# A change to a kernel

A Trainium2 kernel in Tile for eight cores. Each change is traced through the code before it is run; then its result is given, and at the end why.

## The inputs

From the reference program:

~~~python
D_MODEL = 1024
BATCH = 1
SEQ = 512
DEPTH = 1
SSD_D_INNER = 1024
SSD_HEAD_DIM = 64
SSD_HEADS = SSD_D_INNER // SSD_HEAD_DIM
SSD_GROUPS = 2
SSD_STATE = 128
SSD_CONV = 4
SSD_CHUNK = 128
SSD_CONV_DIM = SSD_D_INNER + 2 * SSD_GROUPS * SSD_STATE
ATTN_HEAD_DIM = 128
ATTN_HEADS_PER_GROUP = 4
DILATED_GROUPS = ((128, 1), (512, 4), (2048, 16))
ATTN_HEADS = ATTN_HEADS_PER_GROUP * len(DILATED_GROUPS)
ATTN_WIDTH = ATTN_HEADS * ATTN_HEAD_DIM
ATTN_OUT_WIDTH = ATTN_HEADS_PER_GROUP * ATTN_HEAD_DIM
POOL_WINDOWS = (2, 4, 8, 16)
POOL_WIDTH = 1024
POOL_GROUP_WIDTH = POOL_WIDTH // len(POOL_WINDOWS)
N_BRANCHES = 3
D_FF = 4 * D_MODEL
EPS = 1e-6
IN_SIZES = (SSD_D_INNER, SSD_CONV_DIM, SSD_HEADS, ATTN_WIDTH, ATTN_WIDTH, ATTN_WIDTH, POOL_WIDTH, N_BRANCHES * D_MODEL)
IN_WIDTH = SSD_D_INNER + SSD_CONV_DIM + SSD_HEADS + 3 * ATTN_WIDTH + POOL_WIDTH + N_BRANCHES * D_MODEL
kernel_name = "hybrid_ssd_dilattn_pool_gated"
_drawn_inputs = setup_float32
def setup_float32(seed: int = 0) -> dict:
    key = jax.random.key(0)
    ks = jax.random.split(key, 24)
    n = jax.random.normal
    L, D = DEPTH, D_MODEL
    u01 = jax.random.uniform(ks[9], (L, SSD_HEADS))
    dt0 = jnp.exp(u01 * (math.log(0.1) - math.log(0.001)) + math.log(0.001))
    return {
        "x": n(ks[0], (BATCH, SEQ, D), jnp.float32),
        "c": n(ks[1], (BATCH, D), jnp.float32),
        "w_ada": n(ks[2], (L, D, 6 * D)) * D ** -0.5,
        "b_ada": n(ks[3], (L, 6 * D)) * 0.01,
        "norm1_w": 1.0 + 0.05 * n(ks[4], (L, D)),
        "norm2_w": 1.0 + 0.05 * n(ks[5], (L, D)),
        "w_in": n(ks[6], (L, D, IN_WIDTH)) * D ** -0.5,
        "conv_w": n(ks[7], (L, SSD_CONV, SSD_CONV_DIM)) * SSD_CONV ** -0.5,
        "conv_b": n(ks[8], (L, SSD_CONV_DIM)) * 0.01,
        "dt_bias": dt0 + jnp.log(-jnp.expm1(-dt0)),
        "a_log": jnp.log(jax.random.uniform(ks[10], (L, SSD_HEADS), minval=1.0, maxval=16.0)),
        "d_skip": 1.0 + 0.05 * n(ks[11], (L, SSD_HEADS)),
        "ssd_norm_w": 1.0 + 0.05 * n(ks[12], (L, SSD_D_INNER)),
        "w_ssd_out": n(ks[13], (L, SSD_D_INNER, D)) * SSD_D_INNER ** -0.5,
        "q_norm_w": 1.0 + 0.05 * n(ks[14], (L, ATTN_HEAD_DIM)),
        "k_norm_w": 1.0 + 0.05 * n(ks[15], (L, ATTN_HEAD_DIM)),
        "w_attn_out": n(ks[16], (L, ATTN_OUT_WIDTH, D)) * ATTN_OUT_WIDTH ** -0.5,
        "w_pool_mix": n(ks[17], (L, len(POOL_WINDOWS), POOL_GROUP_WIDTH, POOL_GROUP_WIDTH)) * POOL_GROUP_WIDTH ** -0.5,
        "pool_scale": 1.0 + 0.05 * n(ks[18], (L, POOL_WIDTH)),
        "w_pool_out": n(ks[19], (L, POOL_WIDTH, D)) * POOL_WIDTH ** -0.5,
        "w_out": n(ks[20], (L, D, D)) * D ** -0.5,
        "w_ff1": n(ks[21], (L, D, D_FF)) * D ** -0.5,
        "w_ff2": n(ks[22], (L, D_FF, D)) * D_FF ** -0.5,
    }
def setup_float32(seed=0):
    import zlib
    import numpy as np
    out = dict(_drawn_inputs(seed))
    spreads = {}
    factors = {'b_ada': 3.101,
     'conv_b': 8.0,
     'd_skip': 7.707,
     'ssd_norm_w': 3.972,
     'q_norm_w': 8.0,
     'k_norm_w': 8.0,
     'pool_scale': 3.813}
    for name, (base, spread) in spreads.items():
        noise = np.random.default_rng([zlib.crc32(name.encode()), seed]).standard_normal(out[name].shape)
        drawn = base * np.exp(spread * noise) if base else spread * noise
        out[name] = __import__('jax').numpy.asarray(drawn.astype(out[name].dtype))
    for name, factor in factors.items():
        out[name] = (out[name] * factor).astype(out[name].dtype)
    return out
def setup_inputs():
    return {k: jnp.asarray(v).astype(jnp.bfloat16) for k, v in setup_float32(0).items()}
~~~

## The kernel

This version passes the check below.

~~~python
import math
import ml_dtypes
import numpy as np
import concourse.bass as bass
from concourse import mybir
BF = mybir.dt.bfloat16
F32 = mybir.dt.float32
A = mybir.AluOpType
AF = mybir.ActivationFunctionType
AX = mybir.AxisListType
RG = [list(range(8))]
EPS = 1e-6
NEG = -1e30
DBG = None
def input_shard_spec():
    return {"w_pool_out": (None, None, ("core_a", "core_b", "hbm"))}
def _slopes(n):
    def pow2(k):
        start = 2.0 ** (-8.0 / k)
        return [start ** (i + 1) for i in range(k)]
    c = 2 ** math.floor(math.log2(n))
    s = pow2(n) if c == n else pow2(c) + pow2(2 * c)[0::2][: n - c]
    return np.sort(np.asarray(s, np.float32))[::-1].copy()
def _attn_dist():
    out = np.full((8, 128, 1280), NEG, np.float32)
    a = np.arange(128)[:, None]
    b = np.arange(128)[None, :]
    for r in range(8):
        p = r % 2
        for r2 in range(2):
            for q in range(2):
                for rho in range(2):
                    d = (4 * a + 2 * r2 + p) - (4 * b + 2 * rho + q)
                    c0 = r2 * 512 + (q * 2 + rho) * 128
                    out[r, :, c0:c0 + 128] = np.where((d >= 0) & (d <= 128), -d, NEG)
        d = 4 * (a - b)
        out[r, :, 1024:1152] = np.where(d >= 0, -d, NEG)
        out[r, :, 1152:1280] = np.where((d >= 0) & ((a - b) % 4 == 0), -d, NEG)
    return out.astype(ml_dtypes.bfloat16)
def _pool_band():
    out = np.zeros((8, 128, 272), np.float32)
    s = np.arange(128)[:, None]
    t = np.arange(128)[None, :]
    for r in range(8):
        w = 2 ** (r // 2 + 1)
        inw = (s <= t) & (s > t - w)
        cnt = np.minimum(t + 1, w)
        out[r, :, 0:128] = inw / cnt - (s == t)
        out[r, :, 128:256] = inw / w - (s == t)
        t16 = np.arange(16)[None, :]
        out[r, :, 256:272] = ((s - 128) > t16 - w) / w
    return out.astype(ml_dtypes.bfloat16)
def kernel(tc, ins, outs):
    nc = tc.nc
    PE, DVE, ACT, POOL, SP = nc.tensor, nc.vector, nc.scalar, nc.gpsimd, nc.sync
    def dbg(name, ap):
        if DBG is not None and name in DBG:
            d = nc.dram_tensor(name, list(ap.shape), ap.dtype)
            SP.dma_start(d[:], ap)
    ident_np = np.eye(128, dtype=np.float32)
    sidx = np.arange(128)
    tri_np = (sidx[:, None] <= sidx[None, :]).astype(np.float32)
    cf = nc.inline_tensor(np.ascontiguousarray(np.concatenate([tri_np, ident_np], 1)), name="cf32")
    cb = nc.inline_tensor(np.ascontiguousarray(np.concatenate(
        [ident_np, np.where(tri_np > 0, 0.0, NEG)], 1).astype(ml_dtypes.bfloat16)), name="cbf16")
    sel_np = np.zeros((24, 12, 128), np.float32)
    for j in range(8):
        sel_np[[j, j + 8, j + 16], j] = 1.0
    for j in range(4):
        sel_np[[j, j + 4], 8 + j] = 1.0
    csel = nc.inline_tensor(np.ascontiguousarray(sel_np.reshape(24, -1).astype(ml_dtypes.bfloat16)), name="csel")
    cdist = nc.inline_tensor(_attn_dist(), name="cdist")
    cslope = nc.inline_tensor(np.ascontiguousarray(_slopes(12).reshape(3, 4).T[np.arange(8) // 2]), name="cslope")
    cband = nc.inline_tensor(_pool_band(), name="cband")
    pid = nc.partition_id()
    g = pid // 4
    hi = pid // 2
    par = pid % 2
    bcs = hi % 2
    def dep(a, b, sync=True):
        cls = mybir.DependencyClass.Sync if sync else mybir.DependencyClass.NoSync
        tc.add_manual_dep(a.ins, b.ins.name, mybir.DependencyInfo(cls, mybir.DependencyReason.DATA), reason="order")
    with tc.sbuf_pool(name="sb", bufs=1) as sb, \
            tc.psum_pool(name="ps", bufs=6) as ps, tc.psum_pool(name="ps2", bufs=1) as ps2, \
            nc.allow_non_contiguous_dma(reason="small"), nc.allow_low_precision(reason="bf16"), \
            tc.manual_schedule(engines={mybir.EngineType.PE, mybir.EngineType.DVE, mybir.EngineType.Activation}):
        def pst(dtype=F32, n=512):
            return ps.tile([128, n], dtype, name="pst", tag="pst")
        c_sb = sb.tile([128, 8], BF, name="c_sb")
        SP.dma_start(c_sb[:], ins["c"][0].rearrange("(p k) -> p k", p=128))
        rowsA = sb.tile([56, 128], BF, name="rowsA")
        cb_sb = sb.tile([128, 256], BF, name="cb_sb")
        ACT.dma_start(cb_sb[:], cb[:])
        identb = cb_sb[:, 0:128]
        maskneg = cb_sb[:, 128:256]
        x_sb = sb.tile([128, 4, 1024], BF, name="x_sb", tag="t_x")
        xv = ins["x"][0].rearrange("(t p) d -> p t d", p=128)
        SP.dma_start(x_sb[:, 0], xv[:, 0])
        ACT.dma_start(x_sb[:, 1], xv[:, 1])
        ACT.dma_start(x_sb[:, 2], xv[:, 2])
        w_adaA = sb.tile([128, 8, 256], BF, name="w_adaA", tag="t_adaA")
        SP.dma_start(w_adaA[:], ins["w_ada"][0].rearrange("(p k) n -> p k n", p=128)[:, :, bass.ds(pid * 256, 256)])
        SP.dma_start(x_sb[:, 3], xv[:, 3])
        SP.dma_start(rowsA[0:48, :], ins["b_ada"][0].rearrange("(a b) -> a b", b=128))
        SP.dma_start(rowsA[48:56, :], ins["norm1_w"][0].rearrange("(a b) -> a b", b=128))
        wv = ins["w_in"][0].rearrange("(k p) n -> p k n", p=128)
        w4 = sb.tile([128, 4 * 1024 + 64], BF, name="w4", tag="t_w4")
        def w4s(slot):
            return w4[:, slot * 1024:(slot + 1) * 1024].rearrange("p (k n) -> p k n", k=8)
        w_dt = sb.tile([128, 8, 2], BF, name="w_dt")
        SP.dma_start(w_dt[:], wv[:, :, bass.ds(pid * 2 + 2560, 2)])
        w_bc = w4s(0)
        SP.dma_start(w_bc, wv[:, :, bass.ds(g * 128 + bcs * 256 + 2048, 128)])
        dtp_sb = sb.tile([128, 2, 2], BF, name="dtp_sb")
        SP.dma_start(dtp_sb[:, 0, :], ins["dt_bias"][0, bass.ds(pid * 2, 2)].partition_broadcast(128))
        SP.dma_start(dtp_sb[:, 1, :], ins["a_log"][0, bass.ds(pid * 2, 2)].partition_broadcast(128))
        cf_sb = sb.tile([128, 256], F32, name="cf_sb")
        SP.dma_start(cf_sb[:], cf[:])
        tri = cf_sb[:, 0:128]
        identf = cf_sb[:, 128:256]
        rowsB = sb.tile([78, 128], BF, name="rowsB")
        POOL.dma_start(rowsB[0:48, :], ins["conv_w"][0].rearrange("k (a b) -> (k a) b", b=128))
        POOL.dma_start(rowsB[48:60, :], ins["conv_b"][0].rearrange("(a b) -> a b", b=128))
        POOL.dma_start(rowsB[60:68, :], ins["norm2_w"][0].rearrange("(a b) -> a b", b=128))
        POOL.dma_start(rowsB[68:76, :], ins["ssd_norm_w"][0].rearrange("(a b) -> a b", b=128))
        POOL.dma_start(rowsB[76:77, :], ins["q_norm_w"][:, :])
        POOL.dma_start(rowsB[77:78, :], ins["k_norm_w"][:, :])
        rowsP = sb.tile([4, 256], BF, name="rowsP")
        POOL.dma_start(rowsP[:], ins["pool_scale"][0].rearrange("(a b) -> a b", b=256))
        dsk = sb.tile([128, 1], BF, name="dsk")
        for h in range(2):
            POOL.dma_start(dsk[h * 64:(h + 1) * 64, :], ins["d_skip"][0, bass.ds(pid * 2 + h, 1)].partition_broadcast(64))
        sel = sb.tile([24, 12, 128], BF, name="sel")
        SP.dma_start(sel[:], csel[:].rearrange("p (j m) -> p j m", j=12))
        dist = sb.tile([128, 1280], BF, name="dist", tag="t_mix")
        slope = sb.tile([128, 3], F32, name="slope")
        SP.dma_start(slope[:], cslope[bass.ds(pid, 1), :].squeeze(0).partition_broadcast(128))
        SP.dma_start(dist[:], cdist[bass.ds(pid, 1)].squeeze(0))
        ACT.preload_act_table_set("natural_log_exp_and_others")
        eps_sb = sb.tile([128, 1], F32, name="eps_sb")
        DVE.memset(eps_sb[:], EPS)
        nhalf = sb.tile([128, 12], F32, name="nhalf")
        DVE.memset(nhalf[:], -0.5)
        phalf = sb.tile([128, 4], F32, name="phalf")
        DVE.memset(phalf[:], 0.5)
        onesb = sb.tile([128, 1], BF, name="onesb")
        DVE.memset(onesb[:], 1.0)
        onesf = sb.tile([128, 128], F32, name="onesf")
        DVE.memset(onesf[:], 1.0)
        xw = sb.tile([128, 515], BF, name="xw")
        DVE.memset(xw[:, 0:3], 0.0)
        bcw = sb.tile([128, 2, 515], BF, name="bcw")
        DVE.memset(bcw[:, :, 0:3], 0.0)
        def gather(out, in_, pat, stream):
            with tc.collective(replica_groups=RG, shared_outs=[out], sems=1, stream=stream) as cc:
                (recv,) = cc.sems
                kw = {"rearrange": pat} if "R p S" in pat.split("->")[0] else {"repeat": pat}
                cc.remote_dma_broadcast_einops(out, in_, remote_sem=recv, **kw)
                cc.wait_inc(recv, 16, acquire=[out])
        GP = "R p f -> S p R f"
        wz = sb.tile([128, 512], BF, name="wz", tag="th", bufs=3)
        DVE.memset(wz[:], 0.0)
        wu_ps = pst()
        for _ in range(13):
            PE.matmul(wu_ps[:], lhsT=wz[:, 0:128], rhs=wz[:], start=True, stop=True)
        ce = sb.tile([128, 8], F32, name="ce")
        ACT.activation(ce[:], c_sb[:], AF.Exp, scale=-1.0)
        ss = sb.tile([128, 5], F32, name="ss")
        rs1 = sb.tile([128, 4], F32, name="rs1")
        xn = sb.tile([128, 4, 1024], BF, name="xn", tag="t_xn")
        colsA_ps = pst(BF, 1024)
        tps = [pst(BF, 1024) for _ in range(4)]
        jts = [sb.tile([128, 1024], BF, name=f"junk{t}", tag="junk", bufs=2) for t in range(2)]
        def rstd(c0, c1):
            ACT.activation(rs1[:, c0:c1], ss[:, c0:c1], AF.Ln, scale=1.0 / 1024, bias=eps_sb[:])
            ACT.activation(rs1[:, c0:c1], rs1[:, c0:c1], AF.Exp, scale=-0.5)
        DVE.scalar_tensor_tensor(jts[1][:], x_sb[:, 1], 1.0, x_sb[:, 1], op0=A.mult, op1=A.mult, accum_out=ss[:, 1:2])
        DVE.tensor_scalar(ce[:], ce[:], 1.0, None, op0=A.add)
        cr = sb.tile([128, 8], F32, name="cr")
        DVE.reciprocal(cr[:], ce[:])
        cond = sb.tile([128, 8], BF, name="cond")
        DVE.tensor_tensor(cond[:], c_sb[:], cr[:], op=A.mult)
        ACT.activation(jts[0][:], x_sb[:, 0], AF.Square, accum_out=ss[:, 0:1])
        rstd(0, 1)
        ACT.activation(jts[0][:], x_sb[:, 2], AF.Square, accum_out=ss[:, 2:3])
        rstd(1, 3)
        ACT.activation(jts[0][:, 0:512], x_sb[:, 3, 0:512], AF.Square, accum_out=ss[:, 3:4])
        colsA = sb.tile([128, 56], F32, name="colsA")
        mod_ps = pst()
        modA = sb.tile([128, 2], F32, name="modA")
        def xnorm(t, c0=0, c1=1024):
            DVE.tensor_scalar(xn[:, t, c0:c1], x_sb[:, t, c0:c1], rs1[:, t:t + 1], None, op0=A.mult)
        def xtr(t, ks):
            for k in ks:
                PE.transpose(tps[k // 2][:, (k % 2) * 512 + t * 128:(k % 2) * 512 + (t + 1) * 128],
                             xn[:, t, k * 128:(k + 1) * 128], identb)
        xnorm(0)
        xtr(0, range(8))
        PE.transpose(colsA_ps[:, 0:56], rowsA[:], identb[0:56, 0:56])
        for t in range(2):
            for k in range(8):
                PE.matmul(mod_ps[:, t:t + 1], lhsT=w_adaA[:, k, t * 128:(t + 1) * 128], rhs=cond[:, k:k + 1],
                          start=k == 0, stop=k == 7)
        xnorm(1)
        DVE.tensor_copy(colsA[:], colsA_ps[:, 0:56])
        modA_i = DVE.tensor_tensor(modA[:], mod_ps[:, 0:2], colsA[:, bass.ds(pid * 2, 2)], op=A.add)
        mods = sb.tile([128, 8, 2], F32, name="mods")
        gather(mods[:], modA[:], GP, "m")
        xtr(1, range(8))
        DVE.scalar_tensor_tensor(jts[1][:, 0:512], x_sb[:, 3, 512:1024], 1.0, x_sb[:, 3, 512:1024], op0=A.mult, op1=A.mult,
                                 accum_out=ss[:, 4:5])
        xnorm(2)
        xtr(2, range(8))
        DVE.tensor_tensor(ss[:, 3:4], ss[:, 3:4], ss[:, 4:5], op=A.add)
        rstd(3, 4)
        xnorm(3, 0, 512)
        xnorm(3, 512, 1024)
        xtr(3, range(8))
        nA = sb.tile([128, 2], F32, name="nA")
        ACT.activation(nA[:], dtp_sb[:, 1, :], AF.Exp)
        lds = []
        def ld(t, src, w=3):
            i_ = SP.dma_start(t, src)
            dep(i_, modA_i if len(lds) < w else lds[len(lds) - w])
            lds.append(i_)
        def wload(name, off, slot=None):
            if slot is None:
                t = sb.tile([128, 8, 128], BF, name=name)[:]
            else:
                t = w4s(slot)
            ld(t, wv[:, :, bass.ds(off, 128)])
            return t
        w_xs = wload("w_xs", pid * 128 + 1024, 1)
        w_qkv = sb.tile([128, 8, 9, 128], BF, name="w_qkv", tag="t_qkv")
        for j in range(9):
            ld(w_qkv[:, :, j, :], wv[:, :, bass.ds(hi * 128 + (2576 + 512 * j), 128)])
        w_z = wload("w_z", pid * 128, 2)
        w_u = wload("w_u", pid * 128 + 7184, 3)
        band = sb.tile([128, 272], BF, name="band")
        ld(band[:], cband[bass.ds(pid, 1)].squeeze(0))
        w_g = [wload(f"w_g{m}", pid * 128 + (8208 + 1024 * m)) for m in range(3)]
        w_adaB = sb.tile([128, 8, 512], BF, name="w_adaB", tag="t_adaB")
        ld(w_adaB[:], ins["w_ada"][0].rearrange("(p k) n -> p k n", p=128)[:, :, bass.ds(pid * 512 + 2048, 512)])
        w_mix = sb.tile([128, 8, 256], BF, name="w_mix", tag="t_mix")
        ld(w_mix[:], ins["w_pool_mix"][0].rearrange("g (ih p) o -> p (g ih) o", p=128))
        def oload(name, key, nk):
            t = sb.tile([128, nk, 128], BF, name=name)
            ld(t[:], ins[key][0].rearrange("(k p) n -> p k n", p=128)[:, :, bass.ds(pid * 128, 128)])
            return t
        w_po = sb.tile([128, 4, 2, 128], BF, name="w_po")
        ld(w_po[:], ins["w_pool_out"][0].rearrange("(g p o) n -> p g o n", p=128, o=2))
        w_so = oload("w_so", "w_ssd_out", 8)
        w_ao = oload("w_ao", "w_attn_out", 4)
        w_o = oload("w_o", "w_out", 8)
        w_f1 = sb.tile([128, 8, 512], BF, name="w_f1")
        f1v = ins["w_ff1"][0].rearrange("(k p) n -> p k n", p=128)
        for kk in range(2):
            ld(w_f1[:, kk * 4:kk * 4 + 4], f1v[:, kk * 4:kk * 4 + 4, bass.ds(pid * 512, 512)])
        w_f2 = sb.tile([128, 4, 1024], BF, name="w_f2")
        for jj in range(2):
            ld(w_f2[:, jj * 2:jj * 2 + 2], ins["w_ff2"][0, bass.ds(pid * 512 + jj * 256, 256), :].rearrange("(j p) n -> p j n", p=128))
        hT = sb.tile([128, 8, 512], BF, name="hT", tag="t_hT")
        al1 = sb.tile([128, 8], F32, name="al1")
        mflat = mods[:].rearrange("p r t -> p (r t)")
        DVE.scalar_tensor_tensor(al1[:], mflat[:, 8:16], 1.0, colsA[:, 48:56], op0=A.add, op1=A.mult)
        for k in range(8):
            src = tps[k // 2][:, (k % 2) * 512:(k % 2) * 512 + 512]
            if k not in (2, 4, 6):
                DVE.tensor_scalar(hT[:, k], src, al1[:, k:k + 1], mflat[:, k:k + 1], op0=A.mult, op1=A.add)
            else:
                ACT.activation(hT[:, k], src, AF.Identity, scale=al1[:, k:k + 1], bias=mflat[:, k:k + 1])
        dbg("d_hT", hT[:])
        abias = sb.tile([128, 2, 768], F32, name="abias", tag="t_ab")
        for m in (1, 2):
            for r2 in range(2):
                POOL.tensor_scalar(abias[:, r2, 384 + m * 128:512 + m * 128], dist[:, 896 + m * 128:1024 + m * 128], slope[:, m:m + 1], None,
                                   op0=A.mult)
        POOL.tensor_scalar(abias[:, 0, 0:512], dist[:, 0:512], slope[:, 0:1], None, op0=A.mult)
        cols_ps = pst(BF, 1024)
        PE.transpose(cols_ps[:, 0:78], rowsB[:], identb[0:78, 0:78])
        for o in range(2):
            PE.transpose(cols_ps[:, 78 + 4 * o:82 + 4 * o], rowsP[:, o:256:2], identb[0:4, 0:4])
        payb = sb.tile([128, 256], BF, name="payb")
        bc_ps = pst()
        for k in range(8):
            PE.matmul(bc_ps[:, 0:256], lhsT=w_bc[:, k],
                      rhs=hT[:, k, bass.ds(par, 256, step=2)].rearrange("p (a r) -> p r a", r=2), start=k == 0, stop=k == 7)
        ACT.copy(payb[:], bc_ps[:, 0:256])
        colsB = sb.tile([128, 86], F32, name="colsB")
        ACT.copy(colsB[:], cols_ps[:, 0:86])
        evb = sb.tile([128, 8, 256], BF, name="evb")
        gather(evb[:], payb[:], GP, "b")
        POOL.tensor_scalar(abias[:, 1, 0:512], dist[:, 512:1024], slope[:, 0:1], None, op0=A.mult)
        dt_ps = pst()
        for k in range(8):
            for t in range(4):
                PE.matmul(dt_ps[:, t * 2:t * 2 + 2], lhsT=hT[:, k, t * 128:(t + 1) * 128], rhs=w_dt[:, k, :],
                          start=k == 0 and t == 0, stop=k == 7, skip_group_check=True)
        cols = sb.tile([128, 17], F32, name="cols")
        DVE.tensor_copy(cols[:, 0:4], colsB[:, bass.ds(pid, 4, step=12)])
        DVE.tensor_copy(cols[:, 12:13], colsB[:, bass.ds(pid + 48, 1)])
        DVE.tensor_copy(cols[:, 13:15], colsB[:, bass.ds(g + 56, 2, step=2)])
        hcb = sb.tile([128, 3], F32, name="hcb")
        DVE.tensor_scalar(hcb[:], cols[:, 12:15], 0.5, None, op0=A.mult)
        cdiag = sb.tile([128, 12, 128], BF, name="cdiag")
        for j in range(4):
            DVE.tensor_scalar(cdiag[:, j], identb, cols[:, j:j + 1], None, op0=A.mult)
        dtr = sb.tile([128, 4, 2], F32, name="dtr")
        DVE.tensor_tensor(dtr[:], dt_ps[:, 0:8].rearrange("p (t h) -> p t h", h=2),
                          dtp_sb[:, 0:1, :].broadcast_to([128, 4, 2]), op=A.add)
        dta = sb.tile([128, 4, 2], F32, name="dta")
        DVE.tensor_scalar(dta[:], dtr[:], 0.0, -1.0, op0=A.max, op1=A.mult)
        DVE.scalar_tensor_tensor(dta[:], dta[:], 2.0, dtr[:], op0=A.mult, op1=A.add)
        ACT.activation(dta[:], dta[:], AF.Exp)
        ACT.activation(dta[:], dta[:], AF.Ln, bias=1.0)
        ACT.preload_act_table_set("exp_and_others")
        dt = sb.tile([128, 4, 2], F32, name="dt")
        DVE.scalar_tensor_tensor(dt[:], dtr[:], 0.0, dta[:], op0=A.max, op1=A.add)
        dtA = sb.tile([128, 2, 4], F32, name="dtA")
        DVE.scalar_tensor_tensor(dtA[:].rearrange("p h t -> p t h"), dt[:], -1.0, nA[:].unsqueeze(1).broadcast_to([128, 4, 2]),
                                 op0=A.mult, op1=A.mult)
        xoT = sb.tile([128, 512], BF, name="xoT")
        xo_ps = pst(BF, 1024)
        for t in range(4):
            PE.transpose(xo_ps[:, t * 128:(t + 1) * 128], x_sb[:, t, bass.ds(pid * 128, 128)], identb)
        ACT.copy(xoT[:], xo_ps[:, 0:512])
        def projT(w):
            p_ = pst()
            for k in range(8):
                PE.matmul(p_[:], lhsT=w[:, k], rhs=hT[:, k], start=k == 0, stop=k == 7)
            return p_
        def conv(win, j0):
            cp = pst()
            for k in range(4):
                PE.matmul(cp[:], lhsT=cdiag[:, j0 + k], rhs=win[:, k:k + 512], start=k == 0, stop=k == 3)
            return cp
        def silu1(cp, ci):
            th = sb.tile([128, 512], BF, name=f"th{ci}", tag="th", bufs=3)
            ACT.activation(th[:], cp[:], AF.Tanh, scale=0.5, bias=hcb[:, ci:ci + 1])
            return th
        def silu2(cp, th, out, ci):
            DVE.tensor_scalar(th[:], th[:], 0.5, 0.5, op0=A.mult, op1=A.add)
            DVE.scalar_tensor_tensor(out, cp[:], cols[:, 12 + ci:13 + ci], th[:], op0=A.add, op1=A.mult)
        xsT = sb.tile([128, 512], BF, name="xsT")
        BT = sb.tile([128, 512], BF, name="BT")
        CT = sb.tile([128, 512], BF, name="CT")
        DVE.tensor_copy(cols[:, 4:8], colsB[:, bass.ds(g + 8, 4, step=12)])
        DVE.tensor_copy(cols[:, 8:12], colsB[:, bass.ds(g + 10, 4, step=12)])
        DVE.tensor_copy(cols[:, 15:17], colsB[:, bass.ds(pid + 60, 2, step=8)])
        for j in range(4, 12):
            DVE.tensor_scalar(cdiag[:, j], identb, cols[:, j:j + 1], None, op0=A.mult)
        p_ = projT(w_xs)
        ACT.copy(xw[:, 3:515], p_[:])
        ac_ps = pst()
        PE.matmul(ac_ps[:, 0:8], lhsT=tri, rhs=dtA[:].rearrange("p h t -> p (h t)"), start=True, stop=True)
        cpx = conv(xw, 0)
        acum = sb.tile([128, 8], F32, name="acum")
        DVE.tensor_copy(acum[:], ac_ps[:, 0:8])
        ac3 = sb.tile([128, 24], BF, name="ac3")
        acr = sb.tile([128, 8], F32, name="acr")
        DVE.tensor_copy(ac3[:, 0:8], acum[:])
        DVE.tensor_tensor(acr[:], acum[:], ac3[:, 0:8], op=A.subtract)
        DVE.tensor_copy(ac3[:, 8:16], acr[:])
        DVE.tensor_tensor(ac3[:, 16:24], acr[:], ac3[:, 8:16], op=A.subtract)
        act_ps = pst(BF, 1024)
        thx = silu1(cpx, 0)
        wqk = sb.tile([128, 1], F32, name="wqk")
        DVE.scalar_tensor_tensor(wqk[:], colsB[:, 76:77], 128 ** -0.5, colsB[:, 77:78], op0=A.mult, op1=A.mult)
        dskf = sb.tile([128, 1], F32, name="dskf")
        DVE.tensor_copy(dskf[:], dsk[:])
        silu2(cpx, thx, xsT[:], 0)
        dbg("d_xsT", xsT[:])
        payk = sb.tile([128, 512], BF, name="payk")
        qT = sb.tile([128, 2, 3, 128], BF, name="qT")
        kT = sb.tile([128, 2, 2, 128], BF, name="kT")
        v_sb = sb.tile([128, 2, 2, 128], BF, name="v_sb")
        def proj3(j, r2):
            pj = pst()
            for k in range(8):
                PE.matmul(pj[:, 0:384], lhsT=hT[:, k, bass.ds(par + 2 * r2, 128, step=4)],
                          rhs=w_qkv[:, k, j * 3:j * 3 + 3].rearrange("p a b -> p (a b)"), start=k == 0, stop=k == 7)
            return pj
        sqt = [sb.tile([128, 6, 128], F32, name=f"sq{j}", tag="sqsc", bufs=2) for j in range(2)]
        s6 = [sb.tile([128, 6], F32, name=f"s6{j}") for j in range(2)]
        r6 = [sb.tile([128, 6], F32, name=f"r6{j}") for j in range(2)]
        qkn = [sb.tile([128, 6, 128], BF, name=f"qkn{j}", tag="qp", bufs=2) for j in range(2)]
        pq = {}
        def qk_sq(j, r2):
            ACT.activation(sqt[j][:, r2 * 3:r2 * 3 + 3].rearrange("p a b -> p (a b)"), pq[j, r2][:, 0:384], AF.Square)
        def qk_red(j, r2):
            DVE.tensor_reduce(s6[j][:, r2 * 3:r2 * 3 + 3], sqt[j][:, r2 * 3:r2 * 3 + 3], axis=AX.X, op=A.add)
        def qk_pow(j):
            DVE.tensor_scalar(s6[j][:], s6[j][:], 1.0 / 128, EPS, op0=A.mult, op1=A.add)
            POOL.tensor_tensor(r6[j][:], s6[j][:], nhalf[:, 0:6], op=A.pow)
        def qk_nrm(j):
            for r2 in range(2):
                DVE.tensor_tensor(qkn[j][:, r2 * 3:r2 * 3 + 3], pq[j, r2][:, 0:384].rearrange("p (a b) -> p a b", a=3),
                                  r6[j][:, r2 * 3:r2 * 3 + 3].unsqueeze(2).broadcast_to([128, 3, 128]), op=A.mult)
        def qk_tr(j):
            tp = pst(BF, 1024)
            for m in range(6):
                PE.transpose(tp[:, m * 128:(m + 1) * 128], qkn[j][:, m], identb)
            return tp
        PE.transpose(act_ps[0:24, 0:128], ac3[:], identb)
        acT = sb.tile([24, 2, 128], BF, name="acT")
        DVE.tensor_copy(acT[:, 0], act_ps[0:24, 0:128])
        DVE.tensor_scalar(acT[:, 1], act_ps[0:24, 0:128], -1.0, None, op0=A.mult)
        pq[0, 0] = proj3(0, 0)
        ab_ps = ps2.tile([128, 2, 4, 128], F32, name="ab_ps", tag="big")
        eac = sb.tile([128, 2, 4, 128], BF, name="eac")
        for h in range(2):
            for t in range(4):
                PE.matmul(ab_ps[:, h, t], lhsT=sel[:, h * 4 + t], rhs=acT[:, 0], start=t == 0, stop=False, skip_group_check=True)
        qk_sq(0, 0)
        for m in range(2):
            for q in range(2):
                DVE.tensor_copy(
                    bcw[:, m, 3:515].rearrange("p (a r q) -> p q r a", r=2, q=2)[:, q],
                    evb[:, bass.ds(g * 4 + (2 * m + q), 1), :].squeeze(1).rearrange("p (r a) -> p r a", r=2))
        ACT.activation(eac[:].rearrange("p h t l -> p (h t l)"), ab_ps[:].rearrange("p h t l -> p (h t l)"), AF.Exp)
        pq[0, 1] = proj3(0, 1)
        qk_red(0, 0)
        cd = sb.tile([128, 8], F32, name="cd")
        DVE.tensor_copy(cd[:].rearrange("p (h t) -> p h t", h=2), ab_ps[:, :, :, 127])
        wd = sb.tile([128, 8], F32, name="wd")
        DVE.tensor_tensor(wd[:], cd[:], acum[:], op=A.subtract)
        qk_sq(0, 1)
        cpB = conv(bcw[:, 0], 4)
        qk_red(0, 1)
        qk_pow(0)
        thB = silu1(cpB, 1)
        cpC = conv(bcw[:, 1], 8)
        silu2(cpB, thB, BT[:], 1)
        thC = silu1(cpC, 2)
        ACT.activation(wd[:], wd[:], AF.Exp)
        ACT.activation(cd[:], cd[:], AF.Exp)
        for h in range(2):
            PE.matmul(ab_ps[:, h], lhsT=acT[:, 1], rhs=sel[:, h * 4:h * 4 + 4], start=False, stop=False, skip_group_check=True)
            PE.matmul(ab_ps[:, h], lhsT=identb, rhs=maskneg.unsqueeze(1).broadcast_to([128, 4, 128]), start=False, stop=True,
                      skip_group_check=True)
        dec = sb.tile([128, 2, 4, 128], BF, name="dec")
        qk_nrm(0)
        silu2(cpC, thC, CT[:], 2)
        dbg("d_BT", BT[:])
        dbg("d_CT", CT[:])
        ACT.activation(dec[:].rearrange("p h t l -> p (h t l)"), ab_ps[:].rearrange("p h t l -> p (h t l)"), AF.Exp)
        pq[1, 0] = proj3(1, 0)
        qk_sq(1, 0)
        tpq = qk_tr(0)
        pq[1, 1] = proj3(1, 1)
        DVE.tensor_scalar(qT[:].rearrange("p r m a -> p (r m a)"), tpq[:, 0:768], wqk[:], None, op0=A.mult)
        qk_red(1, 0)
        tx = pst(BF, 1024)
        for t in range(4):
            PE.transpose(tx[:, t * 128:(t + 1) * 128], xsT[:, t * 128:(t + 1) * 128], identb)
        for t in range(3):
            PE.transpose(tx[:, 512 + t * 128:512 + (t + 1) * 128], BT[:, t * 128:(t + 1) * 128], identb)
        cbt_ps = pst()
        for t in range(4):
            PE.matmul(cbt_ps[:, t * 128:(t + 1) * 128], lhsT=BT[:, t * 128:(t + 1) * 128], rhs=CT[:, t * 128:(t + 1) * 128],
                      start=True, stop=True)
        qk_sq(1, 1)
        Brow = sb.tile([128, 3, 128], BF, name="Brow")
        ACT.copy(Brow[:].rearrange("p a b -> p (a b)"), tx[:, 512:896])
        cbt = sb.tile([128, 512], BF, name="cbt", tag="th", bufs=3)
        ACT.copy(cbt[:], cbt_ps[:])
        qk_red(1, 1)
        qk_pow(1)
        X = sb.tile([128, 4, 2, 64], BF, name="X")
        DVE.tensor_tensor(X[:], tx[:, 0:512].rearrange("p (t h e) -> p t h e", t=4, h=2),
                          dt[:].unsqueeze(3).broadcast_to([128, 4, 2, 64]), op=A.mult)
        Xd = sb.tile([128, 3, 2, 64], BF, name="Xd")
        DVE.tensor_tensor(Xd[:], X[:, 0:3], wd[:].rearrange("p (h t) -> p t h", h=2)[:, 0:3].unsqueeze(3).broadcast_to([128, 3, 2, 64]),
                          op=A.mult)
        qk_nrm(1)
        pv0 = proj3(2, 0)
        pv1 = proj3(2, 1)
        tpk = qk_tr(1)
        t3 = tpk[:, 0:768].rearrange("p (r m a) -> p r m a", r=2, m=3)
        evkv = sb.tile([128, 2, 8, 256], BF, name="evkv", tag="t_xn")
        ACT.copy(payk[:, 256:384], pv0[:, 0:128])
        ACT.copy(payk[:, 0:256].rearrange("p (r a) -> p r a", r=2), t3[:, :, 0])
        gather(evkv[:, 0], payk[:, 0:256], GP, "k")
        ACT.copy(v_sb[:, 0].rearrange("p a b -> p (a b)"), pv0[:, 128:384])
        ACT.copy(kT[:], t3[:, :, 1:3])
        ACT.copy(payk[:, 384:512], pv1[:, 0:128])
        gather(evkv[:, 1], payk[:, 256:512], GP, "v")
        ACT.copy(v_sb[:, 1].rearrange("p a b -> p (a b)"), pv1[:, 128:384])
        for h in range(2):
            DVE.tensor_tensor(dec[:, h].rearrange("p t l -> p (t l)"), cbt[:], dec[:, h].rearrange("p t l -> p (t l)"), op=A.mult)
        Ch = sb.tile([128, 2, 3, 128], BF, name="Ch")
        for h in range(2):
            DVE.tensor_tensor(Ch[:, h].rearrange("p t l -> p (t l)"), CT[:, 128:512], eac[:, h, 1:4].rearrange("p t l -> p (t l)"), op=A.mult)
        st_ps = pst()
        for t in range(3):
            PE.matmul(st_ps[:, t * 128:(t + 1) * 128], lhsT=Brow[:, t], rhs=Xd[:, t].rearrange("p h e -> p (h e)"),
                      start=True, stop=True)
        H = sb.tile([128, 3, 128], F32, name="H")
        Hb = sb.tile([128, 3, 128], BF, name="Hb")
        ACT.copy(H[:, 0], st_ps[:, 0:128])
        for t in (1, 2):
            for h in range(2):
                DVE.scalar_tensor_tensor(H[:, t, h * 64:(h + 1) * 64], H[:, t - 1, h * 64:(h + 1) * 64], cd[:, h * 4 + t:h * 4 + t + 1],
                                         st_ps[:, t * 128 + h * 64:t * 128 + (h + 1) * 64], op0=A.mult, op1=A.add)
        ACT.copy(Hb[:], H[:])
        zs = sb.tile([128, 512], BF, name="zs")
        pz = projT(w_z)
        thz = sb.tile([128, 512], BF, name="thz", tag="th", bufs=3)
        ACT.activation(thz[:], pz[:], AF.Tanh, scale=0.5)
        DVE.scalar_tensor_tensor(zs[:], thz[:], 1.0, pz[:], op0=A.add, op1=A.mult)
        y_ps = pst()
        for t in range(4):
            for h in range(2):
                PE.matmul(y_ps[h * 64:(h + 1) * 64, t * 128:(t + 1) * 128], lhsT=X[:, t, h], rhs=dec[:, h, t],
                          start=t == 0, stop=t == 0, skip_group_check=True)
        for t in range(1, 4):
            for h in range(2):
                PE.matmul(y_ps[h * 64:(h + 1) * 64, t * 128:(t + 1) * 128], lhsT=Hb[:, t - 1, h * 64:(h + 1) * 64],
                          rhs=Ch[:, h, t - 1], start=False, stop=True, skip_group_check=True)
        yb = sb.tile([128, 512], BF, name="yb")
        yf = sb.tile([128, 512], F32, name="yf")
        DVE.scalar_tensor_tensor(yf[:], xsT[:], dskf[:], y_ps[:], op0=A.mult, op1=A.add)
        DVE.tensor_tensor(yb[:], yf[:], zs[:], op=A.mult)
        dbg("d_yb", yb[:])
        ysq = sb.tile([128, 512], BF, name="ysq", tag="th", bufs=3)
        ACT.activation(ysq[:], yb[:], AF.Square)
        oT = sb.tile([128, 256], BF, name="oT")
        mx = [sb.tile([128, 1], F32, name=f"mx{r2}") for r2 in range(2)]
        nmx = [sb.tile([128, 1], F32, name=f"nmx{r2}") for r2 in range(2)]
        sm = [sb.tile([128, 1], F32, name=f"sm{r2}") for r2 in range(2)]
        rv = [sb.tile([128, 1], F32, name=f"rv{r2}") for r2 in range(2)]
        scs = [sb.tile([128, 768], F32, name=f"sc{r2}", tag="sqsc", bufs=2) for r2 in range(2)]
        prs = [sb.tile([128, 768], BF, name=f"pr{r2}", tag="qp", bufs=2) for r2 in range(2)]
        pTs = [sb.tile([128, 6, 128], BF, name=f"pT{r2}", tag="pT", bufs=2) for r2 in range(2)]
        def att_scores(r2):
            sc_ps = ps2.tile([128, 1024], F32, name="sc_ps", tag="big")
            for gi in range(2):
                PE.matmul(sc_ps[:, 512 + gi * 128:512 + (gi + 1) * 128], lhsT=qT[:, r2, 1 + gi], rhs=kT[:, r2, gi], start=True, stop=True)
            for q in range(2):
                PE.matmul(sc_ps[:, q * 256:(q + 1) * 256], lhsT=qT[:, r2, 0], rhs=evkv[:, 0, bass.ds(hi * 2 + q, 1), :].squeeze(1),
                          start=True, stop=True)
            DVE.tensor_tensor_reduce(scs[r2][:], sc_ps[:, 0:768], abias[:, r2], 1.0, NEG, A.add, A.max, mx[r2][:])
            DVE.tensor_scalar(nmx[r2][:], mx[r2][:], -1.0, None, op0=A.mult)
            ACT.activation(prs[r2][:], scs[r2][:], AF.Exp, bias=nmx[r2][:], accum_out=sm[r2][:])
        def att_nrm(r2):
            DVE.reciprocal(rv[r2][:], sm[r2][:])
            DVE.tensor_scalar(prs[r2][:], prs[r2][:], rv[r2][:], None, op0=A.mult)
        def att_tr(r2):
            tp = pst(BF, 1024)
            for b in range(6):
                PE.transpose(tp[:, b * 128:(b + 1) * 128], prs[r2][:, b * 128:(b + 1) * 128], identb)
            ACT.copy(pTs[r2][:].rearrange("p a b -> p (a b)"), tp[:, 0:768])
        def att_pv(r2):
            o_ps = pst()
            for b in range(6):
                if b < 4:
                    vv = evkv[:, 1, bass.ds(hi * 2 + b // 2, 1), (b % 2) * 128:(b % 2) * 128 + 128].squeeze(1)
                else:
                    vv = v_sb[:, r2, b - 4]
                PE.matmul(o_ps[:, 0:128], lhsT=vv, rhs=pTs[r2][:, b], start=b == 0, stop=b == 5)
            DVE.tensor_copy(oT[:, r2 * 128:(r2 + 1) * 128], o_ps[:, 0:128])
        gt = {}
        for m in range(3):
            gt[m] = sb.tile([128, 512], BF, name=f"gate{m}")
        def gate(m, hs):
            sl = slice(hs * 256, hs * 256 + 256)
            p_ = pst()
            for k in range(8):
                PE.matmul(p_[:, 0:256], lhsT=w_g[m][:, k], rhs=hT[:, k, sl], start=k == 0, stop=k == 7)
            ACT.activation(gt[m][:, sl], p_[:, 0:256], AF.Tanh, scale=0.5)
        def gate_fin(m, hs):
            sl = slice(hs * 256, hs * 256 + 256)
            DVE.tensor_scalar(gt[m][:, sl], gt[m][:, sl], 0.5, 0.5, op0=A.mult, op1=A.add)
        modB_ps = pst()
        for m in range(4):
            for k in range(8):
                PE.matmul(modB_ps[:, m:m + 1], lhsT=w_adaB[:, k, m * 128:(m + 1) * 128], rhs=cond[:, k:k + 1], start=k == 0, stop=k == 7)
        modB = sb.tile([128, 4], F32, name="modB")
        DVE.tensor_tensor(modB[:], modB_ps[:, 0:4], colsA[:, bass.ds(pid * 4 + 16, 4)], op=A.add)
        modg = sb.tile([128, 8, 4], F32, name="modg")
        gather(modg[:], modB[:], GP, "n")
        att_scores(0)
        u_ps = pst()
        for t in range(4):
            for k in range(8):
                PE.matmul(u_ps[:, t * 128:(t + 1) * 128], lhsT=hT[:, k, t * 128:(t + 1) * 128], rhs=w_u[:, k],
                          start=k == 0, stop=k == 7)
        u_sb = sb.tile([128, 4, 128], BF, name="u_sb")
        ACT.copy(u_sb[:].rearrange("p a b -> p (a b)"), u_ps[:])
        ss_ps = pst()
        for t in range(4):
            PE.matmul(ss_ps[:, t:t + 1], lhsT=ysq[:, t * 128:(t + 1) * 128], rhs=onesb[:], start=True, stop=True)
        ssy = sb.tile([128, 4], F32, name="ssy")
        DVE.tensor_copy(ssy[:], ss_ps[:, 0:4])
        ssg = sb.tile([128, 8, 4], F32, name="ssg")
        gather(ssg[:], ssy[:], GP, "s")
        pl_ps = pst()
        for t in range(4):
            bm = band[:, 0:128] if t == 0 else band[:, 128:256]
            PE.matmul(pl_ps[:, t * 128:(t + 1) * 128], lhsT=u_sb[:, t], rhs=bm, start=t == 0, stop=t == 0, skip_group_check=True)
        for t in range(1, 4):
            PE.matmul(pl_ps[:, t * 128:t * 128 + 16], lhsT=u_sb[:, t - 1], rhs=band[:, 256:272], start=False, stop=True,
                      skip_group_check=True)
        plT = sb.tile([128, 512], BF, name="plT")
        ACT.copy(plT[:], pl_ps[:])
        dbg("d_plT", plT[:])
        pg = sb.tile([128, 8, 512], BF, name="pg", tag="t_x")
        gather(pg[:], plT[:], GP, "p")
        att_scores(1)
        att_nrm(0)
        gate(2, 0)
        sst = sb.tile([128, 4], F32, name="sst")
        DVE.tensor_reduce(sst[:], ssg[:, bass.ds(g * 4, 4), :].rearrange("p r t -> p t r"), axis=AX.X, op=A.add)
        DVE.tensor_scalar(sst[:], sst[:], 1.0 / 512, 4.0 * EPS, op0=A.mult, op1=A.add)
        rsy = sb.tile([128, 4], F32, name="rsy")
        POOL.tensor_tensor(rsy[:], sst[:], nhalf[:, 0:4], op=A.pow)
        att_tr(0)
        att_nrm(1)
        gate_fin(2, 0)
        gate(0, 0)
        rh = sb.tile([128, 8], BF, name="rh")
        DVE.tensor_copy(rh[:, 0:4], rsy[:])
        DVE.tensor_tensor(rh[:, 4:8], rsy[:], rh[:, 0:4], op=A.subtract)
        att_tr(1)
        att_pv(0)
        rt_ps = pst(BF, 1024)
        PE.transpose(rt_ps[0:8, 0:128], rh[:], identb)
        rt = sb.tile([8, 128], BF, name="rt")
        DVE.tensor_copy(rt[:], rt_ps[0:8, 0:128])
        att_pv(1)
        og = sb.tile([128, 8, 256], BF, name="og", tag="t_og")
        gather(og[:], oT[:], GP, "o")
        dbg("d_oT", oT[:])
        rb_ps = pst()
        for t in range(4):
            PE.matmul(rb_ps[:, t * 128:(t + 1) * 128], lhsT=sel[0:8, 8 + t], rhs=rt[:], start=True, stop=True)
        yn = sb.tile([128, 512], BF, name="yn")
        DVE.scalar_tensor_tensor(yn[:], yb[:], cols[:, 16:17], rb_ps[:], op0=A.mult, op1=A.mult)
        dbg("d_yn", yn[:])
        yg = sb.tile([128, 8, 512], BF, name="yg")
        gather(yg[:], yn[:], GP, "y")
        gate_fin(0, 0)
        gate(1, 0)
        gate_fin(1, 0)
        mgf = modg[:].rearrange("p r b -> p (r b)")
        own = sb.tile([128, 4], F32, name="own")
        DVE.tensor_copy(own[:], mgf[:, bass.ds(pid, 4, step=8)])
        g1c, sh2c, sc2c, g2c = (own[:, m:m + 1] for m in range(4))
        a2c = sb.tile([128, 1], F32, name="a2c")
        DVE.scalar_tensor_tensor(a2c[:], sc2c, 1.0, cols[:, 15:16], op0=A.add, op1=A.mult)
        sh2b = sb.tile([128, 8], BF, name="sh2b")
        DVE.tensor_copy(sh2b[:], mgf[:, 8:16])
        mixT = sb.tile([128, 8, 256], BF, name="mixT", tag="t_adaA")
        for gg in range(4):
            tp = pst(BF, 1024)
            for oh in range(2):
                for ih in range(2):
                    PE.transpose(tp[:, oh * 256 + ih * 128:oh * 256 + (ih + 1) * 128],
                                 w_mix[:, gg * 2 + ih, oh:256:2], identb)
            for oh in range(2):
                sc_ = colsB[:, 78 + oh * 4 + gg:79 + oh * 4 + gg]
                if oh == 0:
                    DVE.tensor_scalar(mixT[:, gg * 2 + oh], tp[:, oh * 256:(oh + 1) * 256], sc_, None, op0=A.mult)
                else:
                    ACT.activation(mixT[:, gg * 2 + oh], tp[:, oh * 256:(oh + 1) * 256], AF.Copy, scale=sc_)
        wpf = sb.tile([128, 8, 128], BF, name="wpf")
        for half in range(2):
            wp_ps = pst()
            for gi in range(4):
                gih = half * 4 + gi
                gg, ih = gih // 2, gih % 2
                for oh in range(2):
                    PE.matmul(wp_ps[:, gi * 128:(gi + 1) * 128], lhsT=mixT[:, gg * 2 + oh, ih * 128:(ih + 1) * 128],
                              rhs=w_po[:, gg, oh], start=oh == 0, stop=oh == 1)
            ACT.copy(wpf[:, half * 4:half * 4 + 4].rearrange("p a b -> p (a b)"), wp_ps[:])
        xb = sb.tile([128, 2, 512], F32, name="xb", tag="t_ab")
        x1, x1r = xb[:, 0], xb[:, 1]
        mg = sb.tile([128, 2, 256], BF, name="mg")
        mgg = sb.tile([128, 2, 8, 256], BF, name="mgg")
        m1 = [sb.tile([128, 256], F32, name=f"m1{hs}", tag="m1", bufs=2) for hs in range(2)]
        def pool_out(hs):
            sl = slice(hs * 256, hs * 256 + 256)
            pP = pst()
            for k in range(8):
                PE.matmul(pP[:, 0:256], lhsT=wpf[:, k], rhs=pg[:, k, sl], start=k == 0, stop=k == 7)
            DVE.tensor_tensor(m1[hs][:], pP[:, 0:256], gt[2][:, sl], op=A.mult)
        def attn_out(hs):
            sl = slice(hs * 256, hs * 256 + 256)
            pA = pst()
            for p2 in range(2):
                for i4 in range(4):
                    PE.matmul(pA[:, p2 * 128:(p2 + 1) * 128], lhsT=w_ao[:, i4],
                              rhs=og[:, 2 * i4 + p2].rearrange("e (r a) -> e r a", r=2)[:, :, hs * 64:hs * 64 + 64],
                              start=i4 == 0, stop=i4 == 3)
            m2 = sb.tile([128, 256], F32, name=f"m2{hs}", tag="m2", bufs=2)
            DVE.tensor_tensor(m2[:].rearrange("c (a r p) -> c a r p", r=2, p=2),
                              pA[:, 0:256].rearrange("c (p r a) -> c a r p", p=2, r=2),
                              gt[1][:, sl].rearrange("c (a r p) -> c a r p", r=2, p=2), op=A.mult)
            DVE.tensor_tensor(m1[hs][:], m1[hs][:], m2[:], op=A.add)
        def ssd_out(hs):
            sl = slice(hs * 256, hs * 256 + 256)
            pS = pst()
            for k in range(8):
                PE.matmul(pS[:, 0:256], lhsT=w_so[:, k], rhs=yg[:, k, sl], start=k == 0, stop=k == 7)
            m3 = sb.tile([128, 256], F32, name=f"m3{hs}", tag="m2", bufs=2)
            DVE.tensor_tensor(m3[:], pS[:, 0:256], gt[0][:, sl], op=A.mult)
            DVE.tensor_tensor(mg[:, hs, 0:256], m1[hs][:], m3[:], op=A.add)
            gather(mgg[:, hs], mg[:, hs], GP, f"g{hs}")
        pool_out(0)
        attn_out(0)
        ssd_out(0)
        for m in (2, 1, 0):
            gate(m, 1)
        for m in (2, 1, 0):
            gate_fin(m, 1)
        pool_out(1)
        attn_out(1)
        ssd_out(1)
        g2l = sb.tile([128, 128], F32, name="g2l")
        DVE.tensor_scalar(g2l[:], onesf[:], g2c, None, op0=A.mult)
        g2_ps = pst()
        PE.matmul(g2_ps[:, 0:128], lhsT=g2l[:], rhs=identf, start=True, stop=True)
        g2b = sb.tile([128, 128], F32, name="g2b")
        DVE.tensor_copy(g2b[:], g2_ps[:, 0:128])
        zgt = sb.tile([128, 2, 8, 256], BF, name="zgt", tag="t_w4")
        sqg = [sb.tile([128, 8, 2], F32, name=f"sqg{hs}") for hs in range(2)]
        sqp = [sb.tile([128, 2], F32, name=f"sqp{hs}") for hs in range(2)]
        zp = [sb.tile([128, 256], BF, name=f"zp{hs}") for hs in range(2)]
        x1q = [sb.tile([128, 256], BF, name=f"x1q{hs}") for hs in range(2)]
        def wout(hs):
            sl = slice(hs * 256, hs * 256 + 256)
            pO = pst()
            for k in range(8):
                PE.matmul(pO[:, 0:256], lhsT=w_o[:, k], rhs=mgg[:, hs, k, 0:256], start=k == 0, stop=k == 7)
            DVE.scalar_tensor_tensor(x1[:, sl], pO[:, 0:256], g1c, xoT[:, sl], op0=A.mult, op1=A.add)
            DVE.tensor_scalar(zp[hs][:], x1[:, sl], a2c[:], None, op0=A.mult)
            gather(zgt[:, hs], zp[hs][:], GP, f"z{hs}")
            ACT.activation(x1q[hs][:], x1[:, sl], AF.Square)
        def zsend(hs):
            s2_ps = pst()
            for t2 in range(2):
                PE.matmul(s2_ps[:, t2:t2 + 1], lhsT=x1q[hs][:, t2 * 128:(t2 + 1) * 128], rhs=onesb[:], start=True, stop=True)
            DVE.tensor_copy(sqp[hs][:], s2_ps[:, 0:2])
            gather(sqg[hs][:], sqp[hs][:], GP, f"q{hs}")
        wout(0)
        b_ps = pst()
        for j in range(4):
            for k in range(8):
                PE.matmul(b_ps[:, j:j + 1], lhsT=w_f1[:, k, j * 128:(j + 1) * 128], rhs=sh2b[:, k:k + 1], start=k == 0, stop=k == 7)
        bcol = sb.tile([128, 4], F32, name="bcol")
        zsend(0)
        DVE.tensor_copy(bcol[:], b_ps[:, 0:4])
        wout(1)
        zsend(1)
        def x1rows():
            xr_ps = pst()
            for t in range(4):
                PE.transpose(xr_ps[:, t * 128:(t + 1) * 128], x1[:, t * 128:(t + 1) * 128], identf)
            ACT.copy(x1r, xr_ps[:])
        ff = sb.tile([128, 2, 4, 256], BF, name="ff", tag="t_mix")
        pt = sb.tile([128, 4, 8, 128], BF, name="pt", tag="t_hT")
        late = sb.tile([128, 9216], BF, name="late", tag="t_qkv")
        prx = late[:, 0:4096].rearrange("p (t r f) -> p t r f", t=4, r=8)
        fin = late[:, 4096:8192].rearrange("p (t r c) -> p t r c", t=4, r=8)
        xo = sb.tile([128, 4, 128], BF, name="xo")
        r2s = []
        pf = {}
        sgbs = {}
        def up(hs, j):
            p_ = pst()
            for k in range(8):
                PE.matmul(p_[:, 0:256], lhsT=w_f1[:, k, j * 128:(j + 1) * 128], rhs=zgt[:, hs, k, 0:256], start=k == 0, stop=k == 7)
            pf[hs, j] = p_
        def sigma1(hs):
            s2 = sb.tile([128, 2], F32, name=f"s2{hs}")
            DVE.tensor_reduce(s2[:], sqg[hs][:].rearrange("p r t -> p t r"), axis=AX.X, op=A.add)
            DVE.tensor_scalar(s2[:], s2[:], 1.0 / 1024, EPS, op0=A.mult, op1=A.add)
            sig = sb.tile([128, 2], F32, name=f"sig{hs}")
            POOL.tensor_tensor(sig[:], s2[:], phalf[:, 0:2], op=A.pow)
            r2sq = sb.tile([128, 2], F32, name=f"r2sq{hs}")
            DVE.reciprocal(r2sq[:], s2[:])
            r2s.append(r2sq)
            sh = sb.tile([128, 8], BF, name=f"sh{hs}")
            DVE.memset(sh[:], 0.0)
            DVE.tensor_copy(sh[:, 0:2], sig[:])
            DVE.tensor_tensor(sh[:, 4:6], sig[:], sh[:, 0:2], op=A.subtract)
            sgbs[hs] = sh
        def sigma2(hs):
            st2_ps = pst(BF, 1024)
            PE.transpose(st2_ps[0:8, 0:128], sgbs[hs][:], identb)
            sT = sb.tile([8, 128], BF, name=f"sT{hs}")
            DVE.tensor_copy(sT[:], st2_ps[0:8, 0:128])
            return sT
        def sigma3(hs, sT):
            sb_ps = pst()
            for t in range(2):
                PE.matmul(sb_ps[:, t * 128:(t + 1) * 128], lhsT=sel[0:8, 8 + t], rhs=sT[:], start=True, stop=True)
            sgb = sb.tile([128, 256], F32, name=f"sgb{hs}", tag="m2", bufs=2)
            ACT.copy(sgb[:], sb_ps[:, 0:256])
            sgbs[hs] = sgb
        def act(hs, j):
            v = sb.tile([128, 256], F32, name=f"v{hs}{j}", tag="m1", bufs=2)
            DVE.scalar_tensor_tensor(v[:], sgbs[hs][:], bcol[:, j:j + 1], pf[hs, j][:, 0:256], op0=A.mult, op1=A.add)
            rl = sb.tile([128, 256], BF, name=f"rl{hs}{j}", tag="rl", bufs=3)
            ACT.activation(rl[:], v[:], AF.Relu)
            ACT.activation(ff[:, hs, j], rl[:], AF.Square)
        def ff2(t):
            hs, t2 = t // 2, t % 2
            for hf in range(2):
                pf = pst()
                for j in range(4):
                    PE.matmul(pf[:], lhsT=ff[:, hs, j, t2 * 128:(t2 + 1) * 128], rhs=w_f2[:, j, hf * 512:(hf + 1) * 512],
                              start=j == 0, stop=j == 3)
                dst = pt[:, t, hf * 4:hf * 4 + 4, :]
                src = pf[:].rearrange("p (s c) -> p s c", s=4)
                if hf == 0:
                    DVE.tensor_copy(dst, src)
                else:
                    ACT.copy(dst, src)
            gather(prx[:, t], pt[:, t], "R p S f -> S p R f", f"a{t}")
        def last(t):
            pR = pst()
            for k in range(8):
                PE.matmul(pR[:, 0:128], lhsT=identb, rhs=prx[:, t, k], start=k == 0, stop=k == 7)
            fo = sb.tile([128, 128], F32, name=f"fo{t}", tag="fo", bufs=2)
            DVE.scalar_tensor_tensor(fo[:], pR[:, 0:128], r2s[t // 2][:, t % 2:t % 2 + 1], g2b[:], op0=A.mult, op1=A.mult)
            DVE.tensor_tensor(xo[:, t], fo[:], x1r[:, t * 128:(t + 1) * 128], op=A.add)
            gather(fin[:, t], xo[:, t], "R p c -> S p R c", f"f{t}")
            (SP if t % 2 else ACT).dma_start(outs[0][0, t * 128:(t + 1) * 128, :], fin[:, t].rearrange("p r c -> p (r c)"))
        up(0, 0)
        sigma1(0)
        up(0, 1)
        st_a = sigma2(0)
        up(0, 2)
        sigma3(0, st_a)
        act(0, 0)
        act(0, 1)
        up(0, 3)
        act(0, 2)
        sigma1(1)
        up(1, 0)
        act(0, 3)
        st_b = sigma2(1)
        up(1, 1)
        sigma3(1, st_b)
        ff2(0)
        act(1, 0)
        act(1, 1)
        up(1, 2)
        ff2(1)
        act(1, 2)
        up(1, 3)
        x1rows()
        act(1, 3)
        ff2(2)
        last(0)
        ff2(3)
        last(1)
        last(2)
        last(3)
~~~

## The check

Each version is built for the chip and then run in the instruction-level simulator with its race detector on. The run must end, and the outputs must be finite and agree with the reference within bounds. A version can fail by a data race, a semaphore race, a deadlock, NaN or inf, wrong values, a read of memory that it has not written, or a refusal by the build. The simulator fills memory that was never written with NaN and refuses most reads of bytes that still belong to an earlier tile. Tile gives a tile its slot at its first write; tiles of one tag take their slots in the order in which the code first writes them, while other ready work may be reordered; a deadlock over slots is found when the kernel is built.

## Change 1, to the kernel above

~~~diff
--- before.py
+++ after.py
@@ -160,9 +160,11 @@
         GP = "R p f -> S p R f"
         wz = sb.tile([128, 512], BF, name="wz", tag="th", bufs=3)
         DVE.memset(wz[:], 0.0)
-        wu_ps = pst()
-        for _ in range(13):
-            PE.matmul(wu_ps[:], lhsT=wz[:, 0:128], rhs=wz[:], start=True, stop=True)
+        wu_ps = ps2.tile([128, 1024], F32, name="wu_ps", tag="big")
+        def spin(n, w=512):
+            for _ in range(n):
+                PE.matmul(wu_ps[:, 0:w], lhsT=wz[:, 0:128], rhs=wz[:, 0:w], start=True, stop=True)
+        spin(13)
         ce = sb.tile([128, 8], F32, name="ce")
         ACT.activation(ce[:], c_sb[:], AF.Exp, scale=-1.0)
         ss = sb.tile([128, 5], F32, name="ss")
@@ -196,22 +198,23 @@
                              xn[:, t, k * 128:(k + 1) * 128], identb)
         xnorm(0)
         xtr(0, range(8))
-        PE.transpose(colsA_ps[:, 0:56], rowsA[:], identb[0:56, 0:56])
         for t in range(2):
             for k in range(8):
                 PE.matmul(mod_ps[:, t:t + 1], lhsT=w_adaA[:, k, t * 128:(t + 1) * 128], rhs=cond[:, k:k + 1],
                           start=k == 0, stop=k == 7)
         xnorm(1)
+        xtr(1, range(8))
+        PE.transpose(colsA_ps[:, 0:56], rowsA[:], identb[0:56, 0:56])
+        spin(2)
+        DVE.scalar_tensor_tensor(jts[1][:, 0:512], x_sb[:, 3, 512:1024], 1.0, x_sb[:, 3, 512:1024], op0=A.mult, op1=A.mult,
+                                 accum_out=ss[:, 4:5])
         DVE.tensor_copy(colsA[:], colsA_ps[:, 0:56])
         modA_i = DVE.tensor_tensor(modA[:], mod_ps[:, 0:2], colsA[:, bass.ds(pid * 2, 2)], op=A.add)
+        DVE.tensor_tensor(ss[:, 3:4], ss[:, 3:4], ss[:, 4:5], op=A.add)
         mods = sb.tile([128, 8, 2], F32, name="mods")
         gather(mods[:], modA[:], GP, "m")
-        xtr(1, range(8))
-        DVE.scalar_tensor_tensor(jts[1][:, 0:512], x_sb[:, 3, 512:1024], 1.0, x_sb[:, 3, 512:1024], op0=A.mult, op1=A.mult,
-                                 accum_out=ss[:, 4:5])
         xnorm(2)
         xtr(2, range(8))
-        DVE.tensor_tensor(ss[:, 3:4], ss[:, 3:4], ss[:, 4:5], op=A.add)
         rstd(3, 4)
         xnorm(3, 0, 512)
         xnorm(3, 512, 1024)
@@ -285,6 +288,8 @@
         for k in range(8):
             PE.matmul(bc_ps[:, 0:256], lhsT=w_bc[:, k],
                       rhs=hT[:, k, bass.ds(par, 256, step=2)].rearrange("p (a r) -> p r a", r=2), start=k == 0, stop=k == 7)
+            if k in (1, 3, 5):
+                spin(1, 256)
         ACT.copy(payb[:], bc_ps[:, 0:256])
         colsB = sb.tile([128, 86], F32, name="colsB")
         ACT.copy(colsB[:], cols_ps[:, 0:86])
~~~

### Trace

1. Hunks in order.
   - Warm-up: `wu_ps` moves from `pst()` (pool `ps`, 6 bufs) to `ps2`, tag "big", [128,1024] F32. A helper `spin(n, w)` writes `wu_ps[:, 0:w]` from `wz`, and `spin(13)` replaces the loop.
   - Front end: `xtr(1)` moves ahead of the `colsA_ps` transpose, and that transpose moves after the `mod_ps` matmuls. `spin(2)` is added. The square of the second half of x_sb[3] and the `ss[:,3:4]` sum move earlier on DVE, around `colsA`/`modA`.
   - B/C projection: one `spin(1, 256)` after k = 1, 3, 5.

2. PSUM space. `wu_ps` is 1024*4 = 4096 B per partition, two banks. `ab_ps` is 2*4*128*4 = 4096 B and `sc_ps` is 4096 B, so tag "big" keeps its two banks. With six `pst` banks of 2048 B the total is 8 of 8, unchanged.

3. Can each spin stay in one bank? w=512 writes 2048 B, exactly bank 0 of the tile; w=256 writes 1024 B. The operands are `wz[:,0:128]` and `wz[:,0:w]`, both BF16 SBUF, fully written by `DVE.memset(wz[:], 0.0)`. Columns 512 to 1023 of `wu_ps` are never written, but nothing reads any of `wu_ps`.

4. Slot of "big". The order of first writes is wu_ps (spin(13)), ab_ps (sel matmuls), sc_ps twice. The last `wu_ps` access is the spin after k=5 of the bc loop. ab_ps's first write comes after `proj3(0, 0)`, later on the same PE program order. The release therefore depends on nothing behind it, and no cycle forms. Could stale bits from the spins disturb ab_ps? Its matmuls use `start=t == 0` for each h, and each h is one 2048 B bank. The Trainium skill's PSUM page says that such a first matmul clears the bits of the whole bank on the quadrants written, all 128 partitions here. Columns t=1..3 then overwrite.

5. Slot of "th" (3 bufs). `wz` now lives until the bc loop. The first users in order are wz, th0 (thx), th1 (thB), th2 (thC). th0 and th1 take the two other slots; th2 can take wz's slot, whose last reader is PE in the bc loop, long before `silu1(cpC, 2)`.

6. Slots of "pst". The order of first writes is now tps0..3 (xtr(0)), mod_ps, colsA_ps: six tiles, six slots. The seventh, cols_ps, needs a release: `mod_ps` ends at `modA_i` and `colsA_ps` at `DVE.tensor_copy(colsA[:], ...)`, both earlier than the cols_ps transposes and independent of them. bc_ps takes the other freed slot; dt_ps and xo_ps follow tps releases at the hT evacuation. This closes.

7. Does a spin break the open bc group? bc_ps is opened at k=0 and closed at k=7. At k=1, 3, 5 a `start=True` matmul lands in the "big" bank, a different one, so its clearing cannot reach bc_ps bits. k=2, 4, 6, 7 accumulate as before.

8. DVE order now: xnorm(0), xnorm(1), half square into ss[:,4:5], colsA copy, modA, ss add, xnorm(2). Could the add run before ss[:,3:4] exists? Its writer, the ACT Square of `x_sb[:, 3, 0:512]`, stands earlier in the code, so a dependence is recorded. That Square follows `rstd(1,3)` on ACT, which needs ss[:,1:2] from the first DVE square. No edge points back, and `rstd(3, 4)` still comes after the sum. jts[1] is used only on DVE; jts[0] only on ACT.

9. PE order: xtr(0), mod matmuls, xtr(1), colsA transpose, spin(2), xtr(2). xtr(1) needs `xnorm(1)`, which is ahead of the DVE instructions waiting for PE. The DVE colsA copy waits for the transpose, which waits for xtr(1); xnorm(1) never waits for colsA. No circular wait.

10. Is `colsA` written before modA? Yes: the copy of `colsA_ps[:, 0:56]` precedes `colsA[:, bass.ds(pid * 2, 2)]`. `modA_i` is still defined before `ld` names it. The loads it holds back come after every SP DMA that feeds xnorm, mod or the squares, so SP creates no cycle.

11. PSUM collisions: spin(2) can run while DVE reads colsA_ps and mod_ps, but in other banks. The spins beside the bc matmuls are also on PE and share a bank only with earlier spins. The gather "m" keeps its payload, stream and position before gather "b", so collective semaphores are unaltered.

12. Weighing: no step leads to a failure. The riskiest new access is the reuse of the single "big" slot by spins reaching into the bc loop. It is closed by ab_ps's later first write on PE and its `start=t == 0`. The forecast is that the check passes.

Verdict before the run: it passes the check (chance of passing: 95 in 100).

### Result

The version passed the check.

## Why change 1 passed

A near version deadlocked:

~~~text
concourse.bass_interp.DeadlockException: Deadlock detected!
Tile pg_836 (needed by I-838, InstRemoteDMABroadcastHostgenTriggerAnt from kernel.py::155) is waiting for a slot of tag 't_x' of pool 'sb' (bufs=1); all of that tag's slots are held by x_sb_117.
Tile evkv_643 (needed by I-647, InstRemoteDMABroadcastHostgenTriggerAnt from kernel.py::155) is waiting for a slot of tag 't_xn' of pool 'sb' (bufs=1); all of that tag's slots are held by xn_188.
[cut]
~~~

From that version to this one:

~~~diff
--- before.py
+++ after.py
@@ -161,5 +161,5 @@
         wz = sb.tile([128, 512], BF, name="wz", tag="th", bufs=3)
         DVE.memset(wz[:], 0.0)
-        wu_ps = pst()
+        wu_ps = ps2.tile([128, 1024], F32, name="wu_ps", tag="big")
         def spin(n, w=512):
             for _ in range(n):
~~~

The easiest place to break was the six-slot tag "pst". The spins keep `wu_ps` alive from the warm-up to `spin(1, 256)` in the bc loop. Here `wu_ps = ps2.tile([128, 1024], F32, name="wu_ps", tag="big")` takes the two banks of "big", whose next user `ab_ps` is first written later on PE, so `tps` (4), `mod_ps` and `colsA_ps` make exactly six.

With `wu_ps = pst()` those were seven. `wu_ps`, the four `tps` and `mod_ps` held every slot when `colsA_ps` was first written. `mod_ps` ends at `modA_i`, which needs `colsA` from `colsA_ps`; `tps` end when they are evacuated into `hT`, which needs `mods`, gathered from `modA`; `wu_ps` ends in the bc loop, which needs `hT`. That closes the cycle.

The printed message shows what is stuck behind it: `xn_188` is still to be read by the later `xtr` calls, queued on PE behind the `colsA_ps` transpose, and `x_sb_117` by the `xo_ps` transposes, so `evkv_643` and `pg_836` wait. The "pst" lines are likely in the cut part. The rule is Tile's slot allocation at first write, applied to the code. In the kernel before the change, `wu_ps` ended after 13 matmuls, so its slot was free.

The trace in hindsight. Step 6 decided it: six "pst" tiles in first-write order, with `mod_ps` and `colsA_ps` ending at `modA_i` and the `colsA` copy. Steps 2 and 4 carry the other half: two banks (4096 B) for "big" plus six for "pst" make 8, and `ab_ps` comes after the last spin. The pass settles, for the build and the simulator, the slot cycles of steps 4 to 6 and the DVE and PE order of steps 8 and 9. The PSUM bit and collision points of steps 4, 7 and 11 rest on the code and a skill page; on a chip they were not run.

To carry over. When a change prolongs the life of a tile by adding later writes, recount the tiles of its tag in first-write order, and check that no tile needed to end another's life is itself waiting for a slot that only such an end can free.
